# A change to a kernel

A Trainium2 kernel in raw Bass. Each change is traced through the code before it is run; then its result is given, and at the end why.

## The inputs

From the reference program:

~~~python
D_MODEL = 2048
BATCH = 1
SEQ = 512
DEPTH = 1
N_MEM = 256
MEM_HEADS = 4
MEM_HEAD_DIM = 128
MEM_WIDTH = MEM_HEADS * MEM_HEAD_DIM
MLA_HEADS = 8
QK_NOPE = 128
QK_ROPE = 64
V_HEAD = 128
Q_LORA = 512
KV_LORA = 512
ROPE_THETA = 10000.0
MAX_POS_OFFSET = 4096
Q_BLOCK = 128
MLA_WIDTH = MLA_HEADS * V_HEAD
LRU_WIDTH = 1024
LRU_BLOCKS = 8
LRU_BLOCK_DIM = LRU_WIDTH // LRU_BLOCKS
CONV_WIDTH = 4
CONV_PAD_LEFT = 2
LRU_C = 8.0
MIX_WIDTH = MLA_WIDTH + LRU_WIDTH
SPLIT_CQ = Q_LORA
SPLIT_CKV = SPLIT_CQ + KV_LORA
SPLIT_KPE = SPLIT_CKV + QK_ROPE
SPLIT_LRUX = SPLIT_KPE + LRU_WIDTH
IN_WIDTH = SPLIT_LRUX + LRU_WIDTH
PEER_HEADS = 8
N_KEYS = 128
N_EXPERTS = N_KEYS * N_KEYS
PEER_QUERY = 256
PEER_HALF = PEER_QUERY // 2
PEER_TOPK = 16
TOKEN_BLOCK = 128
DN_ALPHA = (2.0 * DEPTH) ** 0.25
DN_BETA = (8.0 * DEPTH) ** -0.25
LN_EPS = 1e-5
RMS_EPS = 1e-6
kernel_name = "hybrid_mla_rglru_peer_encoder"
~~~

The reference program's inputs, by name, type and shape:

~~~text
x: float32 [1, 512, 2048]
mem: float32 [1, 256, 2048]
positions: int32 [1, 512]
in_ln_g: float32 [2048]
in_ln_b: float32 [2048]
w_in: float32 [1, 2048, 3136]
q_norm_g: float32 [1, 512]
w_uq: float32 [1, 512, 1536]
kv_norm_g: float32 [1, 512]
w_ukv: float32 [1, 512, 2048]
conv_w: float32 [1, 4, 1024]
conv_b: float32 [1, 1024]
lru_wa: float32 [1, 2, 8, 128, 128]
lru_ba: float32 [1, 2, 1024]
lru_wx: float32 [1, 2, 8, 128, 128]
lru_bx: float32 [1, 2, 1024]
lru_lambda: float32 [1, 2, 1024]
attn_out_g: float32 [1, 1024]
lru_out_g: float32 [1, 1024]
w_out: float32 [1, 2048, 2048]
ln1_g: float32 [1, 2048]
ln1_b: float32 [1, 2048]
w_mq: float32 [1, 2048, 512]
w_mk: float32 [1, 2048, 512]
w_mv: float32 [1, 2048, 512]
w_mo: float32 [1, 512, 2048]
ln2_g: float32 [1, 2048]
ln2_b: float32 [1, 2048]
w_pq: float32 [1, 2048, 2048]
sub_keys1: float32 [1, 128, 128]
sub_keys2: float32 [1, 128, 128]
peer_u: float32 [1, 16384, 2048]
peer_v: float32 [1, 16384, 2048]
ln3_g: float32 [1, 2048]
ln3_b: float32 [1, 2048]
~~~

## The kernel

This version passes the check below. Parts that the changes do not touch are left out, as marked.

~~~python
import math
from contextlib import ExitStack
import numpy as np
import concourse.bass as bass
from concourse import mybir
F32 = mybir.dt.float32
I32 = mybir.dt.int32
U32 = mybir.dt.uint32
ALU = mybir.AluOpType
ACT = mybir.ActivationFunctionType
AX = mybir.AxisListType.X
P = 128
D = 2048
# ... lines 14 to 22 left out
LW = 1024
NL = LW // P
PH = 8
NK = 128
TOPK = 16
HK = PH * TOPK
HALVES = 2 * PH
CQ, CKV, KPE, LRUX = 512, 1024, 1088, 2112
ALPHA = 2.0 ** 0.25
LN_EPS = 1e-5
RMS_EPS = 1e-6
ATT_SCALE = (NOPE + ROPE) ** -0.5
MEM_SCALE = 128.0 ** -0.5
TW = 1024
NW = 8
BANK = 512
ARENA = 53184
C_CONVW, C_CONVB, C_BA, C_BX, C_LAM, C_QG, C_KVG, C_AG, C_LG, C_FREQ, C_SIGN = 0, 32, 40, 56, 72, 88, 92, 96, 104, 112, 113
NCOL = 114
TWO_PI_A = 6.28125
TWO_PI_B = float(np.float32(round((2 * math.pi - TWO_PI_A) * 2 ** 20) / 2 ** 20))
TWO_PI_C = float(2 * math.pi - TWO_PI_A - TWO_PI_B)
ROUND = 12582912.0
PAIRS = HEADS // 2
OUT_BANK = 2
def score_bank(m):
    return 3 + m % 3
def turn_bank(m):
    return 6 + m % 2
def query_bank(hp, k):
    return (3 * hp + k) % 2
QUAD = [0, 1, 2, 3]
KEY_BANKS = [6, 4, 6, 6]
VALUE_BANK = [6, 0]
DB = 2
DT = DB * P
ET = 4
CH = 2 * TOPK
HC = 2
TG = 32
PW = 2 * TW
SLOTS = 4
TILES = [40, 32, 32, 24]
FIRST = [sum(TILES[:g]) for g in range(4)]
GCAP = max(TILES)
PQ_AFTER = [2, 5, 8, 11]
# ... lines 69 to 75 stand in the diff
    n = k - HALVES_BEFORE
    return 1 + n if n < 4 else 5 + (n - 4) * (POSITIONS - 8) // (2 * RSTEPS - HALVES_BEFORE - 4)
ROUTE_POS = {8: 2, 15: 3}
W_UNITS = ([f"mix0.{h}.{c}" for h in range(2) for c in QUAD] + ["mix2.0a", "b0.q", "mix2.0", "mix2.1a"]
           + [f"b0.wo{c}" for c in QUAD] + ["mix2.1", "b0.pq0", "b0.pq1", "mix231.2", "mix231.3", "mix31.0", "mix31.1", "b0.pq2", "d.q", "b0.pq3a", "b0.pq3"] + [f"d.wo{c}" for c in QUAD]
           + ["b1.q", "d.pq0", "d.pq1a"] + [f"b1.wo{c}" for c in QUAD] + ["d.pq1", "d.pq2", "d.pq3"])
PART_UNITS = {"mix2.0a": 3, "mix2.0": 1, "mix2.1a": 1, "mix2.1": 3,
              "b0.pq3a": 1, "b0.pq3": 3, "d.pq1a": 1, "d.pq1": 3}
for _t in range(TILES[0]):
    W_UNITS.append(f"U0.{_t}")
    if _t in PQ_AFTER:
        W_UNITS.append(f"b1.pq{PQ_AFTER.index(_t)}")
for _g in range(4):
    W_UNITS += [f"V{_g}.{c}.{l}" for c in QUAD for l in range(TILES[_g] // ET)]
    if _g < 3:
        W_UNITS += [f"U{_g + 1}.{t}" for t in range(TILES[_g + 1])]
def weigh_pos(q):
    if q < TILES[0] // 8:
        return (0, 1, 2, 3, 5)[q]
    g = max(k for k in range(4) if FIRST[k] // 8 <= q)
    i = q - FIRST[g] // 8
    start = sum(TILES[:g]) + sum(TILES[1:g])
    return start + 12 + 8 * i if 8 * i + 8 < TILES[g] else start + TILES[g]
GATES_AFTER = {q: 2 * sum(1 for k in range(2 * RSTEPS) if half_pos(k) < weigh_pos(q - 2)) + 5 for q in range(5, NK // 8)}
def pairs_of(unit):
    if unit in PART_UNITS:
        return PART_UNITS[unit]
    if unit[:4] == "mix0":
        return 2
    return 1 if unit[0] in "UV" or ".wo" in unit else 4
W_AT, _n = {}, 0
for _u in W_UNITS:
    _n += pairs_of(_u)
    W_AT[_u] = _n
PE_STEPS = ([f"b0.x1T{q}" for q in QUAD] + ["b0.qT", "b0.sc", "b0.pT", "b0.pv"] + [f"b0.x2T{q}" for q in QUAD]
            + ["b0.pqT0", "b0.key0", "b0.pqT1", "b0.key1"] + [f"d.x1T{g}" for g in range(4)] + ["b0.pqT2"]
            + [f"d.x1T{g}" for g in range(4, 8)] + ["b0.key2", "d.sc0", "d.sc1", "d.pT0", "b0.pqT3", "d.pT1", "b0.key3",
                                                    "d.pv"]
            + [f"b1.x1T{q}" for q in QUAD] + [f"d.x2T{g}" for g in range(4)] + ["b1.qT", "b1.sc"]
            + [f"d.x2T{g}" for g in range(4, 8)]
            + ["b1.pT", "d.key0.0", "d.key0.1", "b1.pv", "d.key1.0", "d.key1.1", "d.key2.0", "d.key2.1"]
            + [f"b1.x2T{q}" for q in QUAD] + ["d.key3.0", "d.key3.1"]
            + [f"b1.{n}{c}" for c in QUAD for n in ("pqT", "key")])
PE_AT = {n: k + 1 for k, n in enumerate(PE_STEPS)}
ACT_STEPS = ([f"b0.x1T{q}" for q in QUAD] + ["b0.q", "b0.qT", "b0.exp", "b0.pT", "b0.pv"]
             + [f"b0.x2T{q}" for q in QUAD] + ["b0.pq0", "b0.pqT0", "b0.key0", "b0.pq1", "b0.pqT1", "b0.key1", "b0.pq2"]
             + [f"d.x1T{g}" for g in range(4)] + ["b0.pqT2"] + [f"d.x1T{g}" for g in range(4, 8)]
             + ["b0.key2", "d.q", "d.exp0", "d.exp1", "b0.pq3", "d.pT0", "b0.pqT3", "d.pT1", "b0.key3", "d.pv"]
             + [f"b1.x1T{q}" for q in QUAD] + ["b1.q"] + [f"d.x2T{g}" for g in range(4)] + ["b1.qT"]
             + [f"d.x2T{g}" for g in range(4, 8)] + ["b1.exp", "d.pq0", "b1.pT", "d.key0.0", "d.key0.1", "b1.pv"]
             + ["d.pq1", "d.key1.0", "d.key1.1", "d.pq2", "d.key2.0", "d.key2.1"] + [f"b1.x2T{q}" for q in QUAD]
             + ["d.pq3", "d.key3.0", "d.key3.1"] + [f"b1.{n}{c}" for c in QUAD for n in ("pq", "pqT", "key")])
ACT_AT = {n: k + 1 for k, n in enumerate(ACT_STEPS)}
DVE_STEPS = ([f"mix0.{c}" for c in QUAD] + ["ln1_0", "b0.max", "b0.prob", "mix2.0"]
             + [f"b0.wo{c}" for c in QUAD] + ["b0.x2", "mix2.1"]
             + [f"mix{b}.{c}" for c in (2, 3) for b in (2, 3, 1)] + ["ln1_2"]
             + [f"mix{b}.{c}" for c in (0, 1) for b in (3, 1)] + ["ln1_3", "ln1_1", "d.max0", "d.max1", "d.prob0", "d.prob1"]
# ... lines 133 to 139 stand in the diff
MORE_U, MORE_V = (26, 2 * HALVES_BEFORE - 22), (22, 2 * HALVES_BEFORE - 26)
def buffer_turns(times):
    last, turns = {}, []
    for r in range(4 * RSTEPS):
        open_now = [e for e in range(len(times)) if any(a <= r < b for a, b in times[e])]
        e = min(open_now, key=lambda k: last.get(k, -1))
        turns.append((e, last.get(e)))
        last[e] = r
    return turns
ALWAYS = (0, 4 * RSTEPS)
U_TURNS = buffer_turns([[ALWAYS], [ALWAYS], [MORE_U, (U2_FROM, 4 * RSTEPS)], [EARLY]])
V_TURNS = buffer_turns([[ALWAYS], [ALWAYS], [(V2_FROM, 4 * RSTEPS)], [MORE_V], [EARLY]])
U2_LATE = min(r for r in range(U2_FROM, 4 * RSTEPS) if U_TURNS[r][0] == 2)
U_MORE_LAST = max(r for r in range(U2_FROM) if U_TURNS[r][0] == 2)
V_MORE_LAST = max(r for r in range(V2_FROM) if V_TURNS[r][0] == 3)
def fills(turns, r):
    return sum(1 for k in range(r + 1) if turns[k][0] == turns[r][0])
def chunk_of(j):
    return j // 8 if j < RSTEPS // 2 else 12 + (j - RSTEPS // 2) // 8
class InOrder:
    def __init__(self, eng, sem):
        self.eng, self.sem, self.base, self.k, self.outer = eng, sem, 0, 0, []
    def __call__(self, ins, tick=None):
        ins.then_inc(self.sem, 1)
        self.k += 1
        self.eng.wait_ge(self.sem, self.base + self.k)
        if tick is not None:
            self.eng.sem_inc(tick, 1)
    def enter(self, i, per):
        self.outer.append((self.base + self.k, per))
        self.base, self.k = self.base + self.k + i * per, 0
    def leave(self, count):
        start, per = self.outer.pop()
        assert self.k == per, (self.k, per)
        self.base, self.k = start + count * per, 0
def build(nc, x, memT, pos, cols_d, w_once, w_mix, w_row, w_feat, wq_pairs, lru_w, keysT, gains, peer_u, peer_v,
          peer_ut, peer_vt, gates_d, out):
    N_ONCE = w_once.shape[0]
    with ExitStack() as ctx:
        def sem(name):
            return ctx.enter_context(nc.semaphore(name))
        base = nc.sbuf_base
        arena = ctx.enter_context(nc.sbuf_tensor("arena", [P, ARENA], F32))
        at0 = [0]
        def place(name, cols, at=None, dt=F32):
            at = at0[0] if at is None else at
# ... lines 186 to 235 left out
        G = place("g", GCAP * DT, 32768)
# ... lines 237 to 240 left out
        assert at0[0] == SC2 and 32768 + GCAP * DT <= SC2
# ... lines 242 to 244 left out
        WS = place("gate staging", NK * TG, SC2)
        WD = [SCR1, place("gates of tiles", 2048, SC2 + D)]
# ... lines 247 to 254 left out
        CA = place("first part", CH, dt=U32)
# ... lines 256 to 261 left out
        S1D, S2D = place("first keys", DB * HK), place("second keys", DB * HK)
# ... lines 263 to 272 left out
        TB = arena[:, at0[0]:at0[0] + 3 * DT]
        assert at0[0] + 3 * DT <= ARENA
# ... lines 275 to 290 left out
            return ps[:, k:k + 2, :].rearrange("p a n -> p (a n)")
        def col(k):
            return COLS[:, k:k + 1]
        def feature(kt):
            return Y4[:, :, bass.ds(kt, 1), :].rearrange("p b a t -> p b (a t)")
        def by_block(v):
            return v.rearrange("p (b t) -> p b t", b=NB)
        def xrow(b):
            return X[:, b * D:(b + 1) * D]
        consts_set = sem("consts_set")
        consts2_set = sem("consts2_set")
        cols_in = sem("cols_in")
        keys_in = sem("keys_in")
        x_in = [sem(f"x_in{b}") for b in range(NB)]
        mem_in = [sem(f"mem_in{e}") for e in range(2)]
        pos_in = sem("pos_in")
        gain0_in, gain1_in, gain2_in, gain3_in = (sem(f"gain{k}_in") for k in range(4))
        w_full = [sem(f"w_full{s}") for s in range(NW)]
        w_used = sem("w_used")
        mem_ev = sem("mem_ev")
        ln0_done = sem("ln0_done")
        x0T_mm, x0T_ev = sem("x0T_mm"), sem("x0T_ev")
        lw_full = [sem(f"lw_full{e}") for e in range(2)]
        r_mm = sem("r_mm")
        xbank_free, gbank_free, rbank_free = sem("xbank_free"), sem("gbank_free"), sem("rbank_free")
        conv_done, lru_done, u_ready = sem("conv_done"), sem("lru_done"), sem("u_ready")
        tanh_done, lam_abs, lam_exp = sem("tanh_done"), sem("lam_abs"), sem("lam_exp")
        angle, rope_tab = sem("angle"), sem("rope_tab")
        l2_ev = sem("l2_ev")
        rms_sq, rms_added, rms_sum = sem("rms_sq"), sem("rms_added"), sem("rms_sum")
        rms_mm, rms_done = sem("rms_mm"), sem("rms_done")
        kr_done = sem("kr_done")
        kv_ev = sem("kv_ev")
        wq_full = sem("wq_full")
        qpe_mm, qn_mm, qn_ev, qr_done = sem("qpe_mm"), sem("qn_mm"), sem("qn_ev"), sem("qr_done")
        qz_set, qpe_read = sem("qz_set"), sem("qpe_read")
        s_mm, nmx_done, exp_done, p_done = sem("s_mm"), sem("nmx_done"), sem("exp_done"), sem("p_done")
        t_mm, pt_ev, pv_mm, o_ev = sem("t_mm"), sem("pt_ev"), sem("pv_mm"), sem("o_ev")
        wb_full = [sem(f"wb_full{s}") for s in range(SLOTS)]
        wb_used = sem("wb_used")
        steps_mm, steps_ev, steps_dv = sem("steps_mm"), sem("steps_ev"), sem("steps_dv")
        u_full = [sem(f"u_full{e}") for e in range(4)]
        v_full = [sem(f"v_full{e}") for e in range(5)]
        u_free, v_free = sem("u_free"), sem("v_free")
        gel_done, act_done = sem("gel_done"), sem("act_done")
        sk_free, idx_ready, top_done, gate_exp, gated = (sem(n) for n in ("sk_free", "idx_ready", "top_done", "gate_exp", "gated"))
# ... lines 337 to 342 stand in the diff
        y_ready, y_out = sem("y_ready"), sem("y_out")
        dve_done, dve_tick, act_tick = sem("dve_done"), sem("dve_tick"), sem("act_tick")
        block = ctx.enter_context(nc.Block())
        @block.sync
        def _(sp):
            half = KT * MEM // 2
            sp.dma_start(MEMT[:, 0:half], memT[:, 0:half]).then_inc(mem_in[0], 16)
            sp.dma_start(W[:, 0:TW], w_once[0]).then_inc(w_full[0], 16)
            sp.dma_start(MEMT[:, half:2 * half], memT[:, half:2 * half]).then_inc(mem_in[1], 16)
            sp.dma_start(COLS, cols_d).then_inc(cols_in, 16)
            for s in range(1, NW):
                sp.dma_start(W[:, s * TW:(s + 1) * TW], w_once[s]).then_inc(w_full[s], 16)
            def load_x(b):
                sp.dma_start(X[:, b * D:(b + 1) * D], x[b * P:(b + 1) * P, :]).then_inc(x_in[b], 16)
            load_x(0)
            sp.dma_start(GAIN_G, gains[0:1, :].partition_broadcast(P)).then_inc(gain0_in, 16)
            sp.dma_start(GAIN_B, gains[1:2, :].partition_broadcast(P)).then_inc(gain0_in, 16)
            for s in range(NW):
                sp.wait_ge(w_used, s + 1)
                sp.dma_start(W[:, s * TW:(s + 1) * TW], w_once[NW + s]).then_inc(w_full[s], 16)
                if s < 3:
                    load_x(s + 1)
            sp.dma_start(KEYS, keysT).then_inc(keys_in, 16)
            sp.dma_start(TMP.bitcast(I32), pos.partition_broadcast(P)).then_inc(pos_in, 16)
            with sp.Fori(2, N_ONCE // NW) as i:
                for s in range(NW):
                    sp.wait_ge(w_used, i * NW + (s - NW + 1))
                    sp.dma_start(W[:, s * TW:(s + 1) * TW],
                                 w_once[bass.ds(i * NW + s, 1), :, :].rearrange("t p n -> p (t n)")
                                 ).then_inc(w_full[s], 16)
            done = N_ONCE // NW * NW
            for t in range(done, N_ONCE):
                sp.wait_ge(w_used, t - NW + 1)
                sp.dma_start(W[:, (t - done) * TW:(t - done + 1) * TW], w_once[t]).then_inc(w_full[t - done], 16)
            at = [0]
            def pair(src, unit):
                n = at[0]
                s = (n + 1) % SLOTS
                if n < SLOTS:
                    sp.wait_ge(w_used, N_ONCE - 2 * SLOTS + 2 + 2 * n)
                else:
                    sp.wait_ge(wb_used, n - SLOTS + 1)
                sp.dma_start(W2[s], src).then_inc(wb_full[s], 16)
                at[0] += 1
                assert at[0] <= W_AT[unit] and at[0] > W_AT[unit] - pairs_of(unit), (unit, at)
            def pairs(src, first, count, unit):
                for k in range(first, first + count):
                    pair(src[k], unit)
            MQ, MO, PQ = 0, 4, 8
            for h in range(2):
                for c in QUAD:
                    pairs(w_mix, 4 * c + 2 * h, 2, f"mix0.{h}.{c}")
            pairs(w_mix, 0, 3, "mix2.0a")
            pairs(w_row, MQ, 4, "b0.q")
            pairs(w_mix, 3, 1, "mix2.0")
            pairs(w_mix, 4, 1, "mix2.1a")
            for c in QUAD:
                pairs(w_row, MO + c, 1, f"b0.wo{c}")
            pairs(w_mix, 5, 3, "mix2.1")
            pairs(w_row, PQ, 4, "b0.pq0")
            pairs(w_row, PQ + 4, 4, "b0.pq1")
            for c in (2, 3):
                pairs(w_mix, 4 * c, 4, f"mix231.{c}")
            for c in (0, 1):
                pairs(w_mix, 4 * c, 4, f"mix31.{c}")
            pairs(w_row, PQ + 8, 4, "b0.pq2")
            pairs(w_feat, 0, 4, "d.q")
            pairs(w_row, PQ + 12, 1, "b0.pq3a")
            pairs(w_row, PQ + 13, 3, "b0.pq3")
            for c in QUAD:
                pairs(w_row, MO + c, 1, f"d.wo{c}")
            pairs(w_row, MQ, 4, "b1.q")
            pairs(w_feat, 4, 4, "d.pq0")
            pairs(w_feat, 8, 1, "d.pq1a")
            for c in QUAD:
                pairs(w_row, MO + c, 1, f"b1.wo{c}")
            pairs(w_feat, 9, 3, "d.pq1")
# ... lines 420 to 447 stand in the diff
                        sp.wait_ge(wb_used, W_AT[f"V2.3.{TILES[2] // ET - 1}"])
                        sp.dma_start(GAIN3_G, gains[6:7, :].partition_broadcast(P)).then_inc(gain3_in, 16)
                        sp.dma_start(GAIN3_B, gains[7:8, :].partition_broadcast(P)).then_inc(gain3_in, 16)
                    start += 2 * TILES[g]
            p = 0
            for g in range(4):
                for t in range(TILES[g]):
                    pair(peer_ut[FIRST[g] + t], f"U{g}.{t}")
                    if g == 0 and t in PQ_AFTER:
                        c = PQ_AFTER.index(t)
                        pairs(w_row, PQ + 4 * c, 4, f"b1.pq{c}")
                    beside(p)
                    p += 1
                for c in QUAD:
                    for l in range(TILES[g] // ET):
                        pair(peer_vt[(FIRST[g] // ET + l) * 4 + c], f"V{g}.{c}.{l}")
                        beside(p)
                        p += 1
            sp.wait_ge(y_ready, 1)
            sp.dma_start(out[0:P, :], ACC).then_inc(y_out, 16)
            sp.wait_ge(y_ready, 2)
            sp.dma_start(out[P:2 * P, :], ACC1).then_inc(y_out, 16)
            for b in (2, 3):
                for half in range(2):
                    sp.wait_ge(y_ready, 2 * b + half - 1)
                    cols = slice(half * D // 2, (half + 1) * D // 2)
                    sp.dma_start(out[b * P:(b + 1) * P, cols], xrow(b)[:, cols]).then_inc(y_out, 16)
            sp.wait_ge(y_out, 16 * 6)
        @block.gpsimd
        def _(pool):
            pool.memset(IDENT, 0.0).then_inc(consts_set, 1)
            pool.memset(ONES, 1.0).then_inc(consts_set, 1)
            for e in range(2):
                pool.memset(LX[e], 0.0).then_inc(consts_set, 1)
            pool.iota(IOTA, pattern=[[1, NK]], base=0, channel_multiplier=0,
                      allow_small_or_imprecise_dtypes=True).then_inc(consts_set, 1)
            pool.wait_ge(consts_set, 5)
            pool.affine_select(out=IDENT, in_=IDENT, compare_op=ALU.not_equal, fill=1.0, base=0,
                               pattern=[[-1, P]], channel_multiplier=1).then_inc(consts2_set, 1)
            for n in range(NL):
                if n >= 2:
                    pool.wait_ge(r_mm, n - 1)
                pool.dma_start(LWT[n % 2], lru_w[n]).then_inc(lw_full[n % 2], 16)
            pool.wait_ge(lru_done, NL + 1)
            pool.dma_start(WQ, wq_pairs[0]).then_inc(wq_full, 16)
            for e in range(2):
# ... lines 494 to 503 left out
            def load_gates(q):
                pool.wait_ge(g_ready, q - 1)
                pool.dma_start(WD[q % 2].rearrange("p (g n) -> p g n", g=DT // TG),
                               gates_d[:, :, q * 8 * TG:(q + 1) * 8 * TG].rearrange("g p n -> p g n")
                               ).then_inc(wd_in_late[q % 2], 16)
            def u_row(r):
# ... lines 510 to 512 left out
                if r == U2_LATE:
                    pool.wait_ge(gates_out, 16 * (DT // TG))
# ... lines 515 to 538 left out
            for j in range(RSTEPS):
                for s in range(4):
# ... lines 541 to 548 left out
                    for q in range(5, NK // 8):
                        if GATES_AFTER[q] == 4 * j + s:
                            load_gates(q)
        @block.tensor
        def _(pe):
# ... lines 554 to 746 left out
            def mix(blocks, banks, first, count, unit):
                for j in range(first, first + count):
# ... lines 749 to 752 left out
            def mix2(c, first, count, part=""):
                told(f"mix0.{c}")
                mix([2], [c], first, count, f"mix2.{c}{part}")
# ... lines 756 to 759 left out
            def from_xt(k, unit, first=0, count=4):
                for j in range(first, first + count):
# ... lines 762 to 824 left out
            def d_features(k, unit, first=0, count=4):
                for f in range(first, first + count):
                    w = wpair()
                    for kt in range(KT):
                        last = pe.matmul(ps[:, k + f // 2, (f % 2) * DT:(f % 2 + 1) * DT], w[:, kt * P:(kt + 1) * P],
                                         XTD[:, kt * DT:(kt + 1) * DT], start=(kt == 0), stop=(kt == KT - 1))
                    used(last, unit)
            def d_scores():
                evicted("d.q")
                for tb in range(DB):
                    for h in range(MH):
                        last = pe.matmul(ps[:, 2 * tb + h // 2, (h % 2) * MEM:(h % 2 + 1) * MEM],
                                         QTD[:, h * DT + tb * P:h * DT + (tb + 1) * P], KM[:, h * MEM:(h + 1) * MEM],
# ... lines 838 to 845 left out
            def d_memory():
                evicted("d.pT1")
                for h in range(MH):
                    for m in range(2):
                        last = pe.matmul(ps[:, 4 + h // 2, (h % 2) * DT:(h % 2 + 1) * DT],
                                         VM[:, m * 512 + h * P:m * 512 + (h + 1) * P],
                                         DPRT[:, (2 * h + m) * DT:(2 * h + m + 1) * DT], start=(m == 0), stop=(m == 1))
                did(last, "d.pv")
                evicted("d.pv")
                for c in QUAD:
                    w = wpair()
                    for tb in range(DB):
                        if c >= 2:
                            told(f"d.wo{c - 2}.{tb}")
                        for kt in range(4):
                            last = pe.matmul(bank((c % 2) * 2 + tb), OTD[:, kt * DT + tb * P:kt * DT + (tb + 1) * P],
# ... lines 862 to 867 left out
            def d_keys(c):
                evicted(f"d.pq{c}")
                for tb in range(DB):
                    for f in range(4):
                        last = pe.matmul(ps[:, KEY_BANKS[c] + tb, f * P:(f + 1) * P],
                                         QF[c % 2][:, f * DT + tb * P:f * DT + (tb + 1) * P],
# ... lines 874 to 959 left out
            def u_tile(g, t, between=None):
# ... lines 961 to 964 left out
                for kt in range(KT):
                    if kt == KT // 2 and between is not None:
                        one_hots(between, 2)
                    last = pe.matmul(ps[:, (e // 2) % 4, (e % 2) * DT:(e % 2 + 1) * DT], w[:, kt * P:(kt + 1) * P],
                                     XTD[:, kt * DT:(kt + 1) * DT], start=(kt == 0), stop=(kt == KT - 1))
                used(last, f"U{g}.{t}")
            def one_hots(first, count):
                for n in range(first, first + count):
# ... lines 973 to 981 left out
            def v_quad(g, c, l):
                if c == 0 and l % 2 == 0:
                    pe.wait_ge(g_ready, FIRST[g] // 8 + l // 2 + 1)
                w = wpair()
                for tb in range(DB):
                    if l == 0 and g * 4 + c < 2:
                        pe.wait_ge(ws_ev, 8 * (DT // TG))
                    elif l == 0:
                        pe.wait_ge(x_added, 2 * (g * 4 + c - 2) + tb + 1)
                    for i in range(4):
                        t = 4 * l + i
                        last = pe.matmul(bank(4 + (c % 2) * 2 + tb), G[:, t * DT + tb * P:t * DT + (tb + 1) * P],
                                         w[:, i * 512:(i + 1) * 512], start=(t == 0), stop=(t == TILES[g] - 1))
                used(last, f"V{g}.{c}.{l}")
            for t in range(TILES[0]):
                if ONEHOT_FROM <= t < ONEHOT_FROM + DT // 16:
# ... lines 998 to 1016 left out
            for g in range(4):
                for c in QUAD:
                    for l in range(TILES[g] // ET):
                        v_quad(g, c, l)
                if g < 3:
                    for t in range(TILES[g + 1]):
# ... lines 1023 to 1025 left out
        def _(act):
# ... lines 1027 to 1050 left out
            with act.Fori(0, NL // 2) as i:
# ... lines 1052 to 1055 left out
                for e in range(2):
# ... lines 1057 to 1063 left out
                    for q in range(4):
                        dst = (R_ + I_)[q]
                        first = C_BA if q < 2 else C_BX
                        last = act.activation(dst, bank(4 + q), ACT.Sigmoid,
                                              bias=COLS[:, bass.ds(i * 2 + (first + (q % 2) * NL + e), 1)])
# ... lines 1069 to 1082 left out
            def squares(first, count, src):
                for r in range(first, first + count):
                    square(r, src[r - first])
# ... lines 1086 to 1206 left out
                act.activation(GATE[:, c * CH:(c + 1) * CH], GATE[:, c * CH:(c + 1) * CH], ACT.Exp).then_inc(gate_exp, 1)
            steps = [0]
            def gelu_rows():
                j = steps[0]
                steps[0] += 1
                act.wait_ge(u_free, 4 * j + 4)
                if j >= 2:
                    act.wait_ge(act_done, j - 1)
                act.activation(GEL[j % 2], DOT[j % 2], ACT.Gelu).then_inc(gel_done, 1)
                if j == RSTEPS // 2:
                    act.activation(ACC1, xrow(1), ACT.Copy, scale=ALPHA).then_inc(acc_ready, 1)
            def stage_gates(n):
                act.wait_ge(oh_mm, n + 1)
                i = n % 8
                if n == 0:
                    act.wait_ge(u_free, U_MORE_LAST + 1)
                    act.wait_ge(v_free, V_MORE_LAST + 1)
                elif i == 0:
                    act.wait_ge(gates_out, 2 * n)
                evict(WS.rearrange("p (a t) -> p a t", t=TG)[:, :, 4 * i:4 * i + 4],
                      bank(4 + n % 4).rearrange("p (t a) -> p a t", t=4)).then_inc(ws_ev, 1)
            def gelu_dense(g, t):
                act.wait_ge(wb_used, W_AT[f"U{g}.{t + 1}"])
                e = FIRST[g] + t
                act.activation(G[:, t * DT:(t + 2) * DT], bank((e // 2) % 4), ACT.Gelu).then_inc(gl_done, 1)
            def dense_probs_turned(tb):
                product(f"d.pT{tb}")
                did(evict(DPRT.rearrange("p (n t) -> p n t", n=8)[:, :, tb * P:(tb + 1) * P],
                          two_banks(2 * tb).rearrange("p (n t) -> p n t", n=8)), f"d.pT{tb}")
            queries(0)
            queries_turned(0)
            exps("b0.max", PR, 6, 0, "b0.exp")
            probs_turned(0)
            values_of(0)
            turned(0, "x2T")
            pq(0, 0)
            pq_turned(0, 0)
            keys(0, 0)
            act.activation(ACC, xrow(0), ACT.Copy, scale=ALPHA).then_inc(acc_ready, 1)
            pq(0, 1)
            pq_turned(0, 1)
            keys(0, 1)
            gate_exps(0)
            gelu_rows()
            gate_exps(1)
            gelu_rows()
            gelu_rows()
            gelu_rows()
            gelu_rows()
            pq(0, 2)
            d_turned("x1T", 0)
            pq_turned(0, 2)
            d_turned("x1T", 1)
            keys(0, 2)
            product("d.q")
            did(evict(QTD, two_banks(6)), "d.q")
            gate_exps(2)
            for tb in range(DB):
                exps(f"d.max{tb}", DPR[:, tb * 1024:(tb + 1) * 1024], 2 * tb, 1 + tb, f"d.exp{tb}")
            pq(0, 3)
            dense_probs_turned(0)
            pq_turned(0, 3)
            dense_probs_turned(1)
            keys(0, 3)
            gelu_rows()
            product("d.pv")
            did(evict(OTD, two_banks(4)), "d.pv")
            gate_exps(3)
            queries(1)
            d_turned("x2T", 0)
            queries_turned(1)
            d_turned("x2T", 1)
            exps("b1.max", PR, 6, 0, "b1.exp")
            gelu_rows()
            d_pq(0)
            probs_turned(1)
            d_keys(0, 0)
            d_keys(0, 1)
            values_of(1)
            gelu_rows()
            gate_exps(4)
            d_pq(1)
            d_keys(1, 0)
            d_keys(1, 1)
            gelu_rows()
            d_pq(2)
            d_keys(2, 0)
            d_keys(2, 1)
            turned(1, "x2T")
            gate_exps(5)
            gelu_rows()
            d_pq(3)
            d_keys(3, 0)
            gate_exps(6)
            gelu_rows()
            d_keys(3, 1)
            gelu_dense(0, 0)
            gate_exps(7)
            pq(1, 0)
            gelu_rows()
            gelu_dense(0, 2)
            pq_turned(1, 0)
            keys(1, 0)
            gelu_dense(0, 4)
            gate_exps(8)
            pq(1, 1)
            gelu_rows()
            pq_turned(1, 1)
            gelu_dense(0, 6)
            keys(1, 1)
            gate_exps(9)
            pq(1, 2)
            gelu_rows()
            gelu_dense(0, 8)
            pq_turned(1, 2)
            keys(1, 2)
            gelu_dense(0, 10)
            gate_exps(10)
            pq(1, 3)
            pq_turned(1, 3)
            gelu_dense(0, 12)
            keys(1, 3)
            gate_exps(11)
            gelu_rows()
            gelu_dense(0, 14)
            act.wait_ge(tb_mm, 1)
            turn = two_banks(4)
            evict(TB, turn[:, 0:3 * DT]).then_inc(tb_ev, 1)
            t = ONEHOT_FROM // 2 * 2 - 2
            for n in range(DT // 4):
                if n % 8 == 1:
                    gelu_dense(0, t)
                    t += 2
                if n in GELU_AT:
                    gelu_rows()
                stage_gates(n)
            gelu_rows()
            for t in range(t, TILES[0], 2):
                gelu_dense(0, t)
                if t == TILES[0] - 6:
                    gate_exps(12)
            gate_exps(13)
            assert steps[0] == ROWS_BEFORE, steps
            def rows_until(p):
                while steps[0] < RSTEPS and half_pos(2 * steps[0] - 1) <= p:
# ... lines 1352 to 1360 stand in the diff
                    for t in range(TILES[g + 1]):
                        if t % 2:
                            gelu_dense(g + 1, t - 1)
                        rows_until(p)
                        p += 1
            rows_until(POSITIONS)
            assert order == ACT_STEPS and steps[0] == RSTEPS
        @block.vector
        def _(dve):
            link = InOrder(dve, dve_done)
            def tick():
                dve.sem_inc(dve_tick, 1)
            def rsqrt(y, v, t):
                link(dve.tensor_scalar(y.bitcast(I32), v.bitcast(I32), 1, None, ALU.logical_shift_right))
                link(dve.tensor_scalar(y.bitcast(I32), y.bitcast(I32), -1.0, float(0x5f3759df), ALU.mult, ALU.add))
                for _ in range(3):
                    link(dve.tensor_tensor(t, y, y, ALU.mult))
                    link(dve.tensor_tensor(t, t, v, ALU.mult))
                    link(dve.tensor_scalar(t, t, -0.5, 1.5, ALU.mult, ALU.add))
                    link(dve.tensor_tensor(y, y, t, ALU.mult))
            def norm(src, dst, gain, bias, hold=None):
                for k in range(4):
                    last = dve.bn_stats(STATS[:, 6 * k:6 * k + 6], src[:, k * 512:(k + 1) * 512])
                link(last, hold)
                link(dve.bn_aggr(MV, STATS))
                link(dve.tensor_scalar(MV[:, 1:2], MV[:, 1:2], LN_EPS, None, ALU.add))
                rsqrt(RSTD, MV[:, 1:2], NEWTON)
                link(dve.scalar_tensor_tensor(out=dst, in0=src, scalar=MV[:, 0:1], in1=gain, op0=ALU.subtract, op1=ALU.mult))
                return dve.scalar_tensor_tensor(out=dst, in0=dst, scalar=RSTD, in1=bias, op0=ALU.mult, op1=ALU.add)
            dve.sem_inc(conv_done, 2)
            dve.sem_inc(lru_done, 1)
            lam = COLS[:, C_LAM:C_LAM + 16]
            dve.wait_ge(cols_in, 16)
            dve.scalar_tensor_tensor(out=LM[0], in0=lam, scalar=-1.0, in1=lam, op0=ALU.mult, op1=ALU.max
                                     ).then_inc(lam_abs, 1)
            link(dve.tensor_scalar(LM[2], lam, -4.0, 0.0, ALU.mult, ALU.max))
            dve.wait_ge(lam_exp, 1)
            link(dve.tensor_scalar(LM[3], LM[1], 2.0, None, ALU.add))
            link(dve.reciprocal(LM[4], LM[3]))
            link(dve.tensor_tensor(LM[3], LM[1], LM[4], ALU.mult))
            link(dve.tensor_tensor(LM[4], LM[3], LM[3], ALU.mult))
            link(dve.tensor_scalar(LM[5], LM[4], 1.0 / 15, None, ALU.mult))
            for odd in (13, 11, 9, 7, 5, 3):
                link(dve.scalar_tensor_tensor(out=LM[5], in0=LM[5], scalar=1.0 / odd, in1=LM[4],
                                              op0=ALU.add, op1=ALU.mult))
            link(dve.scalar_tensor_tensor(out=LM[5], in0=LM[5], scalar=1.0, in1=LM[3], op0=ALU.add, op1=ALU.mult))
# ... lines 1407 to 1471 left out
            def rms_add(first, r):
                dve.wait_ge(rms_sq, r + 1)
                link(dve.tensor_tensor(TMP2, SQ[first % 2] if r == first + 1 else TMP2, SQ[r % 2], ALU.add))
                dve.sem_inc(rms_added, 2 if r == first + 1 else 1)
# ... lines 1476 to 1485 left out
            def rms(n, first, b, count, gains_at, region):
                for r in range(first + 1, first + count):
                    rms_add(first, r)
# ... lines 1489 to 1661 left out
            def some_rows(n):
                for k in range(rows[0], rows[0] + n):
                    row(k)
                rows[0] += n
# ... lines 1666 to 1677 left out
            def weigh(q, i):
                dve.wait_ge(gl_done, 4 * q + 4)
                if q < 5:
                    dve.wait_ge(wd_in[q % 2], 16 * (q // 2 + 1))
                else:
                    dve.wait_ge(wd_in_late[q % 2], 16 * ((q - 5) // 2 + 1))
                g = G[:, i * 8 * DT:(i + 1) * 8 * DT].rearrange("p (e g t) -> p e g t", e=8, t=TG)
                dve.tensor_tensor(g, g, WD[q % 2].rearrange("p (g e t) -> p e g t", e=8, t=TG), ALU.mult
                                  ).then_inc(g_ready, 1)
            def add_dense(g, c):
                dve.wait_ge(wb_used, W_AT[f"V{g}.{c}.{TILES[g] // ET - 1}"])
                for tb in range(DB):
                    xs = X[:, (2 + tb) * D + c * 512:(2 + tb) * D + (c + 1) * 512]
                    add = bank(4 + (c % 2) * 2 + tb)
                    if g == 0:
                        last = dve.scalar_tensor_tensor(out=xs, in0=xs, scalar=ALPHA, in1=add, op0=ALU.mult, op1=ALU.add)
                    else:
                        last = dve.tensor_tensor(xs, xs, add, ALU.add)
                    last.then_inc(x_added, 1)
            def d_route(n, between):
                b, c = 2 + n % 2, n // 2 - 2
                best_keys(n, f"d.key{c}.{n % 2}")
                some_rows(between)
                best_pairs(b, c)
            def d_gates(n):
                gates(n, 2 + n % 2, n // 2 - 2)
            dve.wait_ge(gain1_in, 32)
            dve.wait_ge(gain2_in, 32)
            for c in QUAD:
                add_mix(0, c, c, f"mix0.1.{c}")
            first_norm(0, "mix0.3")
            biggest(6, 0, "b0.sc", "b0.max")
            probs(PR, 0, "b0.exp", "b0.prob")
            add_mix(2, 0, 0, "mix2.0")
            for c in QUAD:
                add_memory(0, c, 4 + c, f"b0.wo{c}", f"b0.wo{c}")
            layer_norm(0, "b0.wo3", GAIN_G, GAIN_B, "b0.x2")
            add_mix(2, 1, 1, "mix2.1")
            best_keys(0, "b0.key0")
            best_pairs(0, 0)
            best_keys(1, "b0.key1")
            dot(0)
            dot(1)
            best_pairs(0, 1)
            dot(2)
            dot(3)
            gates(0, 0, 0)
            some_rows(2)
            gates(1, 0, 1)
# ... lines 1727 to 1747 stand in the diff
            for tb in range(DB):
                probs(DPR[:, tb * 1024:(tb + 1) * 1024], 1 + tb, f"d.exp{tb}", f"d.prob{tb}")
            best_keys(3, "b0.key3")
            some_rows(2)
            for c in QUAD:
                for tb in range(DB):
                    add_memory(2 + tb, c, (c % 2) * 2 + tb, f"d.wo{c}", f"d.wo{c}.{tb}")
                if c == 0:
                    best_pairs(0, 3)
            dve.wait_ge(gain2_in, 64)
            layer_norm(2, "d.wo3.0", GAIN_G, GAIN_B, "d.x2_0")
            layer_norm(3, "d.wo3.1", GAIN_G, GAIN_B, "d.x2_1")
            gates(3, 0, 3)
            biggest(6, 0, "b1.sc", "b1.max")
            probs(PR, 0, "b1.exp", "b1.prob")
            some_rows(6)
            d_route(4, 2)
            for c in QUAD:
                add_memory(1, c, 4 + c, f"b1.wo{c}", f"b1.wo{c}")
            layer_norm(1, "b1.wo3", GAIN_G, GAIN_B, "b1.x2")
            some_rows(2)
            d_gates(4)
            d_route(5, 2)
            d_gates(5)
            some_rows(2)
            for n in range(6, 12):
                d_route(n, 2)
                if n < 10:
                    some_rows(2)
                d_gates(n)
            some_rows(2)
            dve.wait_ge(tb_ev, 1)
            for n in range(DT // 4):
                one_hot_vectors(n)
                if n % 4 == 1:
                    row_ahead(rows[0])
                if n % 4 == 3:
                    row_add(rows[0])
                    rows[0] += 1
            best_keys(12, "b1.key0")
            best_pairs(1, 0)
            some_rows(2)
            gates(12, 1, 0)
            best_keys(13, "b1.key1")
            best_pairs(1, 1)
            assert rows[0] == 2 * HALVES_BEFORE, rows
            def rows_until(p):
                while rows[0] < 4 * RSTEPS and half_pos(rows[0] // 2) <= p:
                    some_rows(2)
# ... lines 1797 to 1810 left out
            for g in range(4):
                first = FIRST[g] // 8
                for c in QUAD:
# ... lines 1814 to 1817 left out
                    for l in range(TILES[g] // ET):
                        if c == 0:
                            for i in range(TILES[g] // 8):
                                if weigh_pos(first + i) == p:
                                    weigh(first + i, i)
# ... lines 1823 to 1831 left out
                if g < 3:
                    for t in range(TILES[g + 1]):
                        for i in range(TILES[g + 1] // 8):
# ... lines 1835 to 1855 left out
def kernel(**a):
# ... lines 1857 to 1871 left out
    for n in range(0, NL, 2):
        for first in (KPE, LRUX):
            for m in (n, n + 1):
                once.append(tiles(w_in[:, first + m * P:first + (m + 1) * P]))
    for first in (CQ, 0):
        for j in range(4):
            once.append(tiles(w_in[:, first + j * P:first + (j + 1) * P]))
# ... lines 1879 to 1919 left out
    gates_d = nc.dram_tensor("dense_gates", (DT // TG, P, NK * TG), F32, kind="Internal").ap()
    build(nc, *args, gates_d, out)
    r = run(nc, [arrays], core_ids=[0])
    return r.results[0]["y"].reshape(1, S, D)
~~~

## The check

Each version is built for the chip and then run in the instruction-level simulator with its race detector on. The run must end, and the outputs must be finite and agree with the reference within bounds. A version can fail by a data race, a semaphore race, a deadlock, NaN or inf, wrong values, a read of memory that it has not written, or a refusal by the build. The simulator fills memory that was never written with NaN and refuses most reads of bytes that still belong to an earlier tile.

## Change 1, to the kernel above

~~~diff
--- before.py
+++ after.py
@@ -69,7 +69,7 @@
 TURN_AFTER = 17
 ONEHOT_FROM = 19
 RSTEPS = 2 * HK // 4
-HALVES_BEFORE = 38
+HALVES_BEFORE = 37
 ROWS_BEFORE = HALVES_BEFORE // 2 + 1
 POSITIONS = sum(TILES) - TILES[0] + sum(TILES)
 def half_pos(k):
@@ -133,7 +133,7 @@
              + [f"d.wo{c}.{tb}" for c in QUAD for tb in range(DB)] + ["d.x2_0", "d.x2_1", "b1.max", "b1.prob"]
              + [f"b1.wo{c}" for c in QUAD] + ["b1.x2"])
 DVE_AT = {n: k + 1 for k, n in enumerate(DVE_STEPS)}
-GELU_AT = [16 * k + 8 for k in range(4)]
+GELU_AT = [16 * k for k in range(1, 4)]
 U2_FROM = 2 * HALVES_BEFORE + 6
 V2_FROM = 2 * HALVES_BEFORE + 30
 EARLY = (0, 16)
@@ -337,6 +337,7 @@
         tb_mm, tb_ev = sem("tb_mm"), sem("tb_ev")
         hots_ready, oh_mm = sem("hots_ready"), sem("oh_mm")
         ws_ev, gates_out = sem("ws_ev"), sem("gates_out")
+        gates_first = sem("gates_first")
         wd_in = [sem(f"wd_in{e}") for e in range(2)]
         wd_in_late = [sem(f"wd_in_late{e}") for e in range(2)]
         gl_done, g_ready, x_added, acc_ready = sem("gl_done"), sem("g_ready"), sem("x_added"), sem("acc_ready")
@@ -420,28 +421,27 @@
             for c in (2, 3):
                 pairs(w_feat, 4 + 4 * c, 4, f"d.pq{c}")
             def load_gates(q):
-                if q >= 2:
-                    sp.wait_ge(g_ready, q - 1)
                 sp.dma_start(WD[q % 2].rearrange("p (g n) -> p g n", g=DT // TG),
                              gates_d[:, :, q * 8 * TG:(q + 1) * 8 * TG].rearrange("g p n -> p g n")
                              ).then_inc(wd_in[q % 2], 16)
             def store_gates(k):
                 sp.wait_ge(ws_ev, 8 * k + 8)
-                sp.dma_start(gates_d[k], WS).then_inc(gates_out, 16)
+                if k < DT // TG - 1:
+                    sp.dma_start(gates_d[k], WS).then_inc(gates_out, 16)
+                else:
+                    first = 8 * TG
+                    sp.dma_start(gates_d[k][:, 0:first], WS[:, 0:first]).then_inc(gates_first, 16)
+                    sp.dma_start(gates_d[k][:, first:], WS[:, first:]).then_inc(gates_out, 16)
             def beside(p):
                 for k in range(DT // TG):
                     if p == ONEHOT_FROM + 2 * k + SLOTS:
                         store_gates(k)
                         if k == DT // TG - 1:
+                            sp.wait_ge(gates_first, 16)
+                            sp.wait_ge(gates_out, 16 * (DT // TG - 1))
+                            load_gates(0)
                             sp.wait_ge(gates_out, 16 * (DT // TG))
-                            load_gates(0)
                             load_gates(1)
-                if p == TILES[0] + 3:
-                    load_gates(2)
-                if p == TILES[0] + 4:
-                    load_gates(3)
-                if p == TILES[0] + 6:
-                    load_gates(4)
                 start = 0
                 for g in range(4):
                     if p == start + 2 * TILES[g] + SLOTS and g == 2:
@@ -1352,9 +1352,16 @@
                     gelu_rows()
                 if p in ROUTE_POS:
                     gate_exps(12 + ROUTE_POS[p])
+            def load_gates(q):
+                act.wait_ge(g_ready, q - 1)
+                act.dma_start(WD[q % 2].rearrange("p (g n) -> p g n", g=DT // TG),
+                              gates_d[:, :, q * 8 * TG:(q + 1) * 8 * TG].rearrange("g p n -> p g n")
+                              ).then_inc(wd_in[q % 2], 16)
             p = 0
             for g in range(4):
                 for _ in range(TILES[g]):
+                    if p in (1, 2, 4):
+                        load_gates({1: 2, 2: 3, 4: 4}[p])
                     rows_until(p)
                     p += 1
                 if g < 3:
@@ -1727,21 +1734,21 @@
             some_rows(2)
             for k, b in enumerate((2, 3, 1)):
                 add_mix(b, 2, k, "mix231.2")
-            some_rows(6)
+            some_rows(4)
             for k, b in enumerate((2, 3, 1)):
                 add_mix(b, 3, 3 + k, "mix231.3")
             first_norm(2, "mix2.3")
             some_rows(2)
             for k, b in enumerate((3, 1)):
                 add_mix(b, 0, 6 + k, "mix31.0")
-            some_rows(6)
+            some_rows(4)
             for k, b in enumerate((3, 1)):
                 add_mix(b, 1, k, "mix31.1")
             first_norm(3, "mix3.1")
             first_norm(1, "mix1.1")
             best_keys(2, "b0.key2")
             best_pairs(0, 2)
-            some_rows(2)
+            some_rows(4)
             for tb in range(DB):
                 biggest(2 * tb, 1 + tb, f"d.sc{tb}", f"d.max{tb}")
             gates(2, 0, 2)
~~~

### Trace

1. The diff, hunk by hunk.
- `HALVES_BEFORE` goes 38 to 37, which moves `ROWS_BEFORE`, `half_pos`, `MORE_U`, `MORE_V`, `U2_FROM`, `V2_FROM` and `GATES_AFTER`.
- `GELU_AT` goes from [8, 24, 40, 56] to [16, 32, 48].
- A semaphore `gates_first` is added.
- SP: the last `store_gates` is split into columns 0:256 and 256:4096. `load_gates(0)` waits for `gates_first` 16 and `gates_out` 48 or so; loads 2, 3, 4 leave SP.
- ACT: `load_gates(q)` is issued for q = 2, 3, 4 at p = 1, 2, 4, with a `g_ready` wait, into `WD[q % 2]`, signalling `wd_in`.
- DVE: two `some_rows(6)` become `some_rows(4)`; one `some_rows(2)` after `best_pairs(0, 2)` becomes `some_rows(4)`.

2. Build asserts on counts. `ROWS_BEFORE` = 37 // 2 + 1 = 19. The ACT calls of `gelu_rows` before the assert: 1 after `gate_exps(0)`, 4 after `gate_exps(1)` (5), one after `keys(0, 3)` (6), after the `b1.exp` step (7), after `values_of(1)` (8), after `d_keys(1, 1)` (9), after `gate_exps(5)`, `gate_exps(6)`, `pq(1, 0)`, `pq(1, 1)`, `pq(1, 2)`, `gate_exps(11)` (15), three in `GELU_AT` (18), one after the loop (19). This agrees.
 DVE rows: 2, 4, 8, 10, 14, 18, then 20 after `best_keys(3)`, 26, 28 in `d_route(4, 2)`, 30, 32, 34, 54, 56, 72 after 16 rows in the one-hot loop, 74. The assert wants 2 * 37 = 74. It agrees, so no rows are hidden in other helpers called on this path.

3. Split store. `DT // TG` = 256 / 32 = 8. Parts k = 0..6 raise `gates_out` to 112, the tail to 128. `load_gates(0)` reads columns 0:256 of all eight; its waits are `gates_first` 16 and `gates_out` 16 * 7 = 112. Could the tail of part 7 supply increments toward 112 while an earlier store is outstanding? ACT's `stage_gates` waits `gates_out` 2 * n at each n = 8k before overwriting `WS`: at n = 56 that is 112, reached before the tail is issued, because the tail waits `ws_ev` 64. So 112 means seven full stores, and the first part has its own semaphore. `load_gates(1)` reads columns 256:512 after 128. Closed.

4. Moved loads. `WD[0]` for q = 2 is overwritten after `g_ready` 1, which is raised by `weigh(0, ...)`, its reader. For q = 3, `g_ready` 2; q = 4, `g_ready` 3. `wd_in[0]` receives 16 from load 0 and 16 from load 2, the latter after `weigh(0)` observed the former, so the counts are ordered. An ACT-queue DMA is HWDGE, which the Trainium skill's DMA page allows for plain copies. Weighing positions are 0, 1, 2, 3, 5; ACT blocks at p = 1 on `g_ready` 1, whose `weigh(0)` needs `gl_done` 4, produced long before. Nothing fails here.

5. The reordered DVE rows against ACT's gelu steps. The gelu wait is `act.wait_ge(u_free, 4 * j + 4)`. How many dots has DVE done when it has done R rows? The printed start is `dot(0)`, `dot(1)`, `dot(2)`, `dot(3)`, after which only rows run. The body of `row` is left out, but the one-hot loop splits a row into `row_ahead(rows[0])` and `row_add(rows[0])`, one of each per row. 
 The lead is tested against printed schedules: `rows_until` on ACT issues gelu j once `half_pos(2 * j - 1) <= p`, that is after rows up to 4j - 1, and at that time 4j + 4 dots are wanted: a lead of four. The old totals also fit: 76 rows + 4 = 80 = 4 * 20, exactly the 20 gelus of the old `ROWS_BEFORE`. So `u_free` = R + 4 at R rows.

6. First trips. Gelu j = 0 needs 4, met by the opening dots. j = 1 needs 8, R = 4: DVE has rows 2 after `gates(0, 0, 0)` and 4 after `gates(1, 0, 1)`. j = 2 needs 12, R = 8: met after the first `some_rows(4)`. j = 3 needs 16, R = 12: rows reach 10 after `first_norm(2, ...)` and 14 after the second `some_rows(4)`. j = 4 needs 20, R = 16.

7. Where does DVE reach R = 16? After the second `some_rows(4)` it has R = 14, so `u_free` = 18. The next DVE lines are `add_mix(b, 1, k, "mix31.1")`, `first_norm(3, ...)`, `first_norm(1, ...)`, `best_keys(2, "b0.key2")`, `best_pairs(0, 2)`, and only then `some_rows(4)`. Previously the count at that place was 4 + 6 + 2 + 6 = 18, so `u_free` was 22, above 20.

8. Does `b0.key2` depend on gelu j = 4? ACT's printed order is `gate_exps(1)`, `gelu_rows()` four times (j = 1 to 4), then `pq(0, 2)`, `d_turned("x1T", 0)`, `pq_turned(0, 2)`, `d_turned("x1T", 1)`, `keys(0, 2)`. The diff leaves this order alone. The step list `ACT_STEPS` places `b0.pq2`, `b0.pqT2` and `b0.key2` in that order, and `PE_STEPS` places `b0.pqT2` ahead of `b0.key2`. The PE's turned queries come from ACT's eviction of `b0.pq2`, and the key product from its eviction of `b0.pqT2`. Both lie behind gelu j = 4 in ACT's own stream. The wait inside `best_keys` is left out, but its argument names that step and its scores come from that product, whichever of PE's or ACT's counter it uses.

9. Could another engine raise `u_free`? The pool's U loads use `u_full`; `u_free` counts rows read, as `act.wait_ge(u_free, U_MORE_LAST + 1)` shows, and DVE is the reader. Could DVE pass `best_keys` early? Its key scores do not exist until ACT moves. The cycle is: ACT at gelu 4 waits `u_free` 20; DVE holds it at 18 and waits for `b0.key2`; `b0.key2` needs ACT past gelu 4.

10. Later places, briefly. Gelu j = 5 needs R = 20, which `some_rows(2)` after `best_keys(3, ...)` gives before `d.wo`; j = 6 needs 24 and gets 26; j = 7 needs 28 and gets 28. The early V buffer turns are rows 2, 5, 8, 11, 14; row 14 too now falls behind `best_keys(2)`. Its region is in lines left out.

11. Weighing. The gate stores and loads are ordered, and the build asserts hold. The row redistribution leaves only 14 rows, 18 dots, before a DVE wait that lies behind an ACT wait for 20. This cycle holds on every schedule because both engines' orders are fixed. The remaining doubt is the hidden body of `row`, whose lead of four is fixed by three printed counts. The forecast is a hang.

Verdict before the run: it deadlocks (chance of passing: 7 in 100).

### Result

The version deadlocked.

~~~text
DeadlockException: Deadlock detected!
simulate(): machine quiescent with 13 timeline(s) still parked — deadlock:
  Core 0: ACT waits for DVE, DVE waits for ACT.
  The program has branches, so an instruction said to be still to come may never run.
  Core 0: ACT is stuck at I-9735 (EventSemaphore, just before kernel.py:1215): u_free (Sem182) is 18 and must be >= 20. DVE I-15301 (ISA, kernel.py:1640) would add 1, but comes 58 instructions after I-11846, where DVE is stuck; 237 more instructions would add to it.
  Core 0: DVE is stuck at I-11846 (EventSemaphore, just before kernel.py:1584): steps_ev (Sem171) is 19 and must be >= 30. ACT I-9738 (Activation, kernel.py:1030) would add 1, but comes 2 instructions after I-9735, where ACT is stuck; 64 more instructions would add to it.
  Core 0: SP is stuck at I-305 (DMACopy, kernel.py:386): wb_used (Sem169) is 60 and must be >= 61. PE I-4614 (Matmult, kernel.py:829) would add 1, but comes 41 instructions after I-4567, where PE is stuck; 307 more instructions would add to it.
  Core 0: PL is stuck at I-1135 (RegisterMove, just before kernel.py:521): u_free (Sem182) is 18 and must be >= 19. DVE I-15301 (ISA, kernel.py:1640) would add 1, but comes 58 instructio
~~~

## Trying a fix

Steps 7 and 8 found it: ACT's gelu 4 wants `u_free` 20, while DVE, at 18, wants `steps_ev` 30 in `best_keys(2)`. Sixteen rows must precede it. Step 4 missed that `g_ready` 1 does not order load 2 after the tail store; ACT needs `gates_out` 128.

~~~diff
--- before.py
+++ after.py
@@ -1354,4 +1354,5 @@
                     gate_exps(12 + ROUTE_POS[p])
             def load_gates(q):
+                act.wait_ge(gates_out, 16 * (DT // TG))
                 act.wait_ge(g_ready, q - 1)
                 act.dma_start(WD[q % 2].rearrange("p (g n) -> p g n", g=DT // TG),
@@ -1742,5 +1743,5 @@
             for k, b in enumerate((3, 1)):
                 add_mix(b, 0, 6 + k, "mix31.0")
-            some_rows(4)
+            some_rows(6)
             for k, b in enumerate((3, 1)):
                 add_mix(b, 1, k, "mix31.1")
@@ -1749,5 +1750,5 @@
             best_keys(2, "b0.key2")
             best_pairs(0, 2)
-            some_rows(4)
+            some_rows(2)
             for tb in range(DB):
                 biggest(2 * tb, 1 + tb, f"d.sc{tb}", f"d.max{tb}")
~~~

Rows now run 8, 10, 16, then 18 after `best_pairs(0, 2)`, so `u_free` is 20 before `best_keys(2)` and the total stays 74. Rows 0 to 15, the `EARLY` range, also finish before it. The added wait depends only on SP's tail store, released by `ws_ev` 64, which ACT has already produced. The remaining risk is a buffer or index order in left-out lines that the smaller `HALVES_BEFORE` shifts and the first hang hid. Chance of passing: 77 in 100.

The patched version passed the check.

The run confirms that the deadlock is gone; the patched version was not run on a chip. The patch cures it, but takes back two of the three row changes; six rows in the first `some_rows(4)` instead would also bring sixteen. "Sixteen rows must precede it" holds only while ACT's order stands. "ACT needs `gates_out` 128" is false: SP waits for 128 before issuing `U0.39`, which ACT's `gelu_dense(0, 38)` awaits.

## Why change 1 failed

The rule is that a wait must not need work placed behind another wait that itself needs the first engine to move on. It follows from the two fixed instruction streams. Before the change, 18 rows stood in front of `best_keys(2, "b0.key2")`, and gelu 4 needs 16 of them; the change left 14.

A chip would hang too: each engine has its own instruction stream, and the Trainium skill on debugging hangs lists unsatisfiable semaphore waits as a cause. Not run.

The trace in hindsight. The forecast was right. Step 7 decided it, with 14 rows and 18 dots, and step 8 supplied the other half of the cycle. One slip: step 1 says "`gates_out` 48 or so", but `16 * (DT // TG - 1)` is 112, as step 3 then has it. Step 5 inferred the lead of four with the body of `row` left out, and the printed 18 confirms it. Step 8 left open which counter `best_keys` waits on: it is `steps_ev`. Step 10 left row 14's early buffer open; the patched version puts that row back in front of `best_keys(2, ...)`, so its run does not test that order. Step 4's finding on the moved loads stands, since SP waits for `gates_out` 128 at position 37, before it issues the last two weight pairs of `U0`, and ACT has waited for their use before position 0. The split store passes with the patched version, and the loads moved to ACT pass with one wait more than they need.

To carry over. When a change moves counted work past a wait on one engine, recount the semaphore at that wait. Compare it with each threshold the other engine must meet before it issues the step being waited for.
